# A change to a kernel

A Trainium2 kernel in raw Bass for eight cores. Each change is traced through the code before it is run; then its result is given, and at the end why.

## The inputs

From the reference program:

~~~python
D_MODEL = 1024
BATCH = 1
SEQ = 1024
DEPTH = 1
CHUNK = 64
N_META = 16
N_HEADS = 8
HEAD_DIM = 64
V_HEAD_DIM = 2 * HEAD_DIM
QK_COLS = N_HEADS * 2 * HEAD_DIM
ATTN_WIDTH = N_HEADS * V_HEAD_DIM
ROPE_DIMS = HEAD_DIM // 4
ROPE_THETA = 500000.0
Q_BLOCK = 128
NEG_INF = -1e30
CONV_WIDTH = D_MODEL
CONV_K = 31
SPLIT_IDX = [QK_COLS, 2 * QK_COLS, 2 * QK_COLS + ATTN_WIDTH,
             2 * QK_COLS + ATTN_WIDTH + 2 * CONV_WIDTH]
IN_COLS = 2 * QK_COLS + ATTN_WIDTH + 2 * CONV_WIDTH + 2 * D_MODEL
PEER_HEADS = 8
PEER_KEYS = 128
PEER_N = PEER_KEYS * PEER_KEYS
PEER_DKEY = 256
PEER_TOPK = 16
PEER_TOKEN_BLOCK = 128
LN_EPS = 1e-5
DEEPNORM_ALPHA = (2 * DEPTH) ** 0.25
DEEPNORM_BETA = (8 * DEPTH) ** -0.25
kernel_name = "hybrid_diffattn_conformer_peer_block"
~~~

The reference program's inputs, by name, type and shape, before any split over the cores:

~~~text
x: float32 [1, 1024, 1024]
meta: float32 [16, 1024]
ln_in_g: float32 [1024]
ln_in_b: float32 [1024]
w_in: float32 [1, 1024, 7168]
b_in: float32 [1, 7168]
lambda_q1: float32 [1, 64]
lambda_k1: float32 [1, 64]
lambda_q2: float32 [1, 64]
lambda_k2: float32 [1, 64]
subln_g: float32 [1, 128]
w_attn_proj: float32 [1, 1024, 1024]
dw_kernel: float32 [1, 31, 1024]
dw_bias: float32 [1, 1024]
conv_ln_g: float32 [1, 1024]
conv_ln_b: float32 [1, 1024]
w_conv_proj: float32 [1, 1024, 1024]
b_conv_proj: float32 [1, 1024]
w_out: float32 [1, 1024, 1024]
b_out: float32 [1, 1024]
ln1_g: float32 [1, 1024]
ln1_b: float32 [1, 1024]
peer_wq: float32 [1, 1024, 2048]
peer_subkeys: float32 [1, 8, 2, 128, 128]
peer_u: float32 [1, 16384, 1024]
peer_v: float32 [1, 16384, 1024]
ln2_g: float32 [1, 1024]
ln2_b: float32 [1, 1024]
~~~

## The kernel

This version passes the check below. Parts that the changes do not touch are left out, as marked.

~~~python
import math
import concourse.bass as bass
from concourse import mybir
F32 = mybir.dt.float32
F32R = mybir.dt.float32r
U32 = mybir.dt.uint32
ACT = mybir.ActivationFunctionType
ALU = mybir.AluOpType
AX = mybir.AxisListType
CORES = 8
P = 128
D = 1024
KD = D // P
T = 1024
M = 16
L = T + M
CHUNK = 64
HEADS = 8
HD = 64
ROT = HD // 8
TAPS = 31
PAD = TAPS - 1
K = 16
KEYS = 128
HALF = 4
TILES = T // P + 1
BANK = 512
LN_EPS = 1e-5
ALPHA = 2.0 ** 0.25
LAM_INIT = 0.8 - 0.6 * math.exp(0.0)
LOWEST = -3.0e38
O_LIMIT = 1.6e18
MASKED = -1e30
OWN = PAD
META = PAD + T
COLS = PAD + L
C_QKV = 0
C_GLU = C_QKV + 12
C_QKV2 = C_GLU + 16
C_FILL = C_QKV2 + 12
FILL_GROUPS = [("gate", 0), ("gate", 1), ("conv", 0), ("gate", 2), ("conv", 1), ("gate", 3)]
C_ATTN = C_FILL + 4 * len(FILL_GROUPS)
C_OUT = C_ATTN + 8
C_QUERY = C_OUT + 8
C_U = C_QUERY + 16
C_V = C_U + 128
CHUNKS = C_V + 128
UGROUPS = 32
SEARCH = 2
PICKS = 29
CANDS = 4 * K + (K - 4) * 4
BATCH = 4
BATCHES = P // BATCH
GATES = [32 + 13 * b // 5 for b in range(BATCHES)]
COEFS = 120
WHOLE = [C_ATTN + x for x in (0, 1, 4, 5)] + [C_OUT + x for x in (4, 5, 6, 7)] + list(range(C_U + SEARCH + 4, C_U + SEARCH + 29))
BATCHES = P // BATCH
RUNS = [0, C_ATTN, C_U, C_V]
SPOTS = [(0, 1, 2, 3, 10, 11, 12, 13, 14, 15), (0, 1, 2, 3, 10, 11, 12, 13, 14, 15, 18, 19, 20, 21),
         (0, 1, 2, 3, 10, 11, 12, 13, 14), (0, 1, 2, 3, 10, 11, 12, 13, 14, 16, 17)]
HIGHS = [(4, 5, 6, 7, 8, 9)] * 2 + [(4, 5, 6, 7, 8)] * 2
LENT = {16: C_V - 1, 17: C_V - 1, 18: C_FILL + 16, 19: C_FILL + 16, 20: C_FILL + 16, 21: C_FILL + 16}
SLOTS = 22
# ... lines 64 to 81 left out
class Chain:
    def __init__(self, eng, sem):
        self.eng, self.sem, self.n = eng, sem, 0
    def mark(self, ins):
        ins.then_inc(self.sem, 1)
        self.n += 1
        return self.n
    def then(self, ins):
        self.eng.wait_ge(self.sem, self.mark(ins))
def row(ap, n=P):
    return ap.rearrange("(o d) -> o d", o=1).to_broadcast([n, ap.shape[0]])
def tile_cols(t):
    if t == TILES - 1:
        return META, M
    return OWN + t * P, P
def encoder_block(nc, A, out):
    def sem(name):
        return nc.alloc_semaphore(name=name)
    base = 16512
    def place(name, shape, at, dt=F32):
        return nc.alloc_sbuf_tensor_at(name, shape, dt, offset=base + at)
    KB = 1024
    identity = place("identity", [P, P], 0)
    X = 512 + 64 * KB
    TAIL = X + 128 * KB
    HT = COLS * KD * 4
    KT = X + 2 * HT
    VA = KT + HALF * L * 4
# ... lines 110 to 113 left out
    W = VA + TILES * BANK * 4
    h_own = place("h_own", [P, D], W)
    UP = W + 4 * KB
    u_pad = place("u_pad", [P, KD, PAD + P], UP)
    YC = UP + KD * (PAD + P) * 4
    y_conv = place("y_conv", [P, KD, P], YC)
    MK = YC + 4 * KB
    kmask = place("kmask", [P, L], MK, F32R)
    PR = MK + L * 4
# ... lines 123 to 125 left out
    part_slot = [place(f"part{j}", [P, D], x, F32R) for j, x in enumerate(slot_at)]
    ring = Ring()
    WT = PR + 2 * L * 4
    wT = place("wT", [P, TILES, P], WT)
    QT = WT + TILES * P * 4
    qT = place("qT", [P, HALF, P], QT)
    o_all = place("o_all", [P, HEADS, P], QT + 2 * KB)
    SM = QT + 6 * KB + 64
    xin = place("xin", [P, 2, D], VA)
    xn = place("xn", [P, 2, D], VA + 8 * KB)
    ln_g = place("ln_g", [P, D], UP)
    ln_b = place("ln_b", [P, D], UP + 4 * KB)
    k_tok = place("k_tok", [P, 2, BANK], PR)
    rot = place("rot", [P, 4, 8, ROT], PR + 4 * KB)
    glu_t = place("glu_t", [P, 2, PAD + P], YC)
    glu_a = place("glu_a", [P, 2, PAD + P], YC + 1280)
    glu_parts = place("glu_parts", [P, 2, PAD + P], YC + 2560)
    prod = [place("prod0", [P, 4, P], PR + 5 * KB), place("prod1", [P, 4, P], QT + 4 * KB)]
    mask_raw = place("mask_raw", [P, L], QT + 2 * KB)
    qk_bias = place("qk_bias", [P, D], WT)
    def beside(name, r):
        return place(name, [P, BANK], (X + r * COLS * 4 + 640 + 31) // 32 * 32)
    tg = [beside(f"tg{g}", KD + g) for g in range(4)]
    cd = [beside(f"cd{f}", KD + 4 + f) for f in range(2)]
    v_bias = [beside(f"v_bias{f}", KD + 6 + f) for f in range(2)]
# ... lines 151 to 165 left out
    G = X + 64 * KB
# ... lines 167 to 197 left out
    at = SM
    def small(name, shape, dt=F32):
        nonlocal at
        n = 4
        for x in shape[1:]:
            n *= x
        h = place(name, shape, at, dt)
        at += (n + 31) // 32 * 32
        return h
# ... lines 207 to 217 left out
    lam = small("lam", [P, 6])
    sub_g = small("sub_g", [P, 2])
    stats = small("stats", [P, 2, 6])
    mv = small("mv", [P, 2, 2])
    std = small("std", [P, 2, 2])
    negmax = small("negmax", [P, 2])
    sums = small("sums", [P, 2, 2])
    rr = small("rr", [P, 2, 2])
    o_ms = small("o_ms", [P, 5, HEADS])
    iota = small("iota", [P, KEYS])
    eps = small("eps", [P, 1])
    ln_sum = small("ln_sum", [P, 2, 3])
    PS = nc.alloc_psum_tensor("ps", [P, 8, BANK], F32)
    raw_in = [sem(f"raw_in{j}") for j in range(SLOTS)]
    hi_made, lo_made, used = sem("hi_made"), sem("lo_made"), sem("used")
    first_in, rope_in, mask_in, param_in = sem("first_in"), sem("rope_in"), sem("mask_in"), sem("param_in")
    qkb_in, vb_in = sem("qkb_in"), sem("vb_in")
    x_first = [sem("x_first0"), sem("x_first1")]
    x_in = [sem("x_in0"), sem("x_in1")]
    x_used, ln_var, ln_std, ln_xn = sem("x_used"), sem("ln_var"), sem("ln_std"), sem("ln_xn")
    ln_tr, ln_hi, ln_lo = sem("ln_tr"), sem("ln_hi"), sem("ln_lo")
    chain, act_chain, eps_set = sem("chain"), sem("act_chain"), sem("eps_set")
    halved, mask_made, lam_sum, lam_exp = sem("halved"), sem("mask_made"), sem("lam_sum"), sem("lam_exp")
    glu_copied, glu_sum, glu_ev, u_done, u_masked = sem("glu_copied"), sem("glu_sum"), sem("glu_ev"), sem("u_done"), sem("u_masked")
    tap_done, conv_done = sem("tap_done"), sem("conv_done")
# ... lines 243 to 252 left out
    m_done, m_tr, m_hi, m_lo, m_late = (sem("m_" + x) for x in ("done", "tr", "hi", "lo", "late"))
    o_late = sem("o_late")
    ln1_in, r_var, r_std, h1_done = (sem(x) for x in ("ln1_in", "r_var", "r_std", "h1_done"))
    h_tr, h_hi, h_lo, h_all = (sem("h_" + x) for x in ("tr", "hi", "lo", "all"))
    sub_in = sem("sub_in")
    qy_ev, qy_tr, qy_tev, qy_s, qy_sev = (sem("qy_" + x) for x in ("ev", "tr", "tev", "s", "sev"))
    cv_found, cv_exp, picked, p_tr, p_ev = (sem(x) for x in ("cv_found", "cv_exp", "picked", "p_tr", "p_ev"))
    ge, g_mm, g_ev = (sem(x) for x in ("ge", "g_mm", "g_ev"))
    hot_dve, hot_act, hot_bare = (sem(x) for x in ("hot_dve", "hot_act", "hot_bare"))
    vt, cf_done, ch, cl = sem("vt"), sem("cf_done"), sem("ch"), sem("cl")
    ln2_in, f_first, f_var, f_std = (sem(x) for x in ("ln2_in", "f_first", "f_var", "f_std"))
    f_done, f_out = sem("f_done"), sem("f_out")
    ATTN_ORDER = (2, 3, 0, 1, 6, 7, 4, 5)
    OUT_ORDER = (0, 1, 4, 5, 2, 3, 6, 7)
    def chunk_source(i):
        if C_ATTN <= i < C_OUT:
            return A["weights"][C_ATTN + ATTN_ORDER[i - C_ATTN]]
        if C_OUT <= i < C_QUERY:
            return A["weights"][C_OUT + OUT_ORDER[i - C_OUT]]
        if i < C_U:
            return A["weights"][i]
        return A["u"][i - C_U] if i < C_V else A["v"][i - C_V]
    def hi(i):
        return part_slot[ring.hi[i]][:, :]
    def lo(i):
        return part_slot[ring.lo[i]][:, :]
    def raw(i):
        return raw_slot[ring.raw[i]][:, :]
    five = PS[:, 0:5, :].rearrange("p b c -> p (b c)")
    S = [five[:, 0:L], five[:, 5 * BANK - L:5 * BANK]]
    REST = L - 2 * BANK
    KEY_RUNS = [[(0, BANK), (BANK, BANK), (2 * BANK, REST)], [(REST, BANK), (REST + BANK, BANK), (0, REST)]]
    W_AT = [(5, j * P) for j in range(4)] + [(6, P + j * P) for j in range(3)] + [(5, 0), (5, P)]
    W_RUNS = [(0, 4), (4, 3), (7, 2)]
    AHEAD = (2, 2)
    FILL = 7
    def fill_bank(g):
        return FILL if g < len(FILL_GROUPS) - 1 else 4
    def glu_bank(x):
        return W_AT[0][0] if x % 4 == 1 else FILL
    def half_tiles(bank, f, n=P):
        return PS[:, bank, :].rearrange("p (k c) -> p k c", k=4)[:, :, 0:n]
    LN_ROWS = [P] * 8 + [PAD + M]
    def ln_cols(j):
        if j < TILES - 1:
            return [(0, P, OWN + j * P)]
        return [(0, PAD, 0), (PAD, M, META)]
    def meta_part(j, c0):
        return j == TILES - 1 and c0 == META
    def ln_bank(f):
        return 6 + f
    def scaled_by_act(b):
        return b % 3 != 2
    def batch_count(b):
        return len([x for x in range(b + 1) if scaled_by_act(x) == scaled_by_act(b)])
    def fused(x):
        return x % 8 in (3, 6)
    def taps_until(u):
        return 4 * u if u <= TILES else 4 * TILES + 5 * (u - TILES)
    def qkv_first(half):
        return C_QKV2 if half else C_QKV
    def qkv_done(eng, half, u):
        first = qkv_first(half)
        if u == 0:
            eng.wait_ge(used, first + 4)
        elif u == TILES:
            eng.wait_ge(used, first + 8)
        elif u == 2 * TILES:
            eng.wait_ge(used, first + 12)
        else:
            eng.wait_ge(pj, half * 16 + (u if u < TILES else u - 1))
    def unit_bank(u):
        return 5 if u == 2 * TILES else u % 4
    def unit_tile(u):
        return 0 if u == 0 else (u - 1) % TILES
    with nc.Block() as block:
        @block.sync
        def _(sp):
            sp.dma_start(xin[:, 0, :], A["x"][0]).then_inc(x_first[0], 16)
            for dst, src in ((ln_g[:, :], row(A["ln_in_g"])), (ln_b[:, :], row(A["ln_in_b"])),
                             (identity[:, :], A["identity"])):
                sp.dma_start(dst, src).then_inc(first_in, 16)
            in_values = min(i for i in range(CHUNKS) if ring.raw[i] >= 18)
            for i in range(CHUNKS):
                if i == in_values:
                    sp.wait_ge(at_o, HEADS)
                if ring.raw_before[i] is not None:
                    sp.wait_ge(used, ring.raw_before[i] + 1)
                sp.dma_start(raw(i), chunk_source(i)).then_inc(raw_in[ring.raw[i]], 16)
                if i == 1:
                    sp.dma_start(xin[:, 1, :], A["x"][1]).then_inc(x_first[1], 16)
            sp.wait_ge(vt, 8)
            sp.dma_start(ln2_g[:, :], row(A["ln2_g"])).then_inc(ln2_in, 16)
            sp.dma_start(ln2_b[:, :], row(A["ln2_b"])).then_inc(ln2_in, 16)
            for f in range(2):
                w = slice(f * BANK, f * BANK + BANK)
                sp.wait_ge(f_done, f + 1)
                sp.dma_start(out[:, w], final[:, w]).then_inc(f_out, 16)
            sp.wait_ge(f_out, 32)
        @block.gpsimd
        def _(pool):
            for dst, src in ((cos_t[:, :, :], A["rope_cos"]), (sin_t[:, :, :], A["rope_sin"])):
                pool.dma_start(dst, src).then_inc(rope_in, 16)
            for j in range(2, TILES):
                pool.wait_ge(x_used, j - 1)
                if j < TILES - 1:
                    pool.dma_start(xin[:, j % 2, :], A["x"][j]).then_inc(x_in[j % 2], 16)
                else:
                    pool.dma_start(xin[0:PAD + M, j % 2, :], A["halo_meta"]).then_inc(x_in[j % 2], 16)
                if j == 2:
                    pool.dma_start(qk_bias[:, :], row(A["qk_bias"][0])).then_inc(qkb_in, 16)
            for dst, src in ((mask_raw[:, :], A["kmask"]), (qsel_raw[:, :], A["qsel"])):
                pool.dma_start(dst, src).then_inc(mask_in, 16)
            for dst, src in ((chan[:, :, :], A["chan"]), (taps[:, :, :], A["taps"]), (hmask[:, :], A["hmask"]),
                             (lamv[:, 0, :], row(A["lambda_q1"])), (lamv[:, 1, :], row(A["lambda_k1"])),
                             (lamv[:, 2, :], row(A["lambda_q2"])), (lamv[:, 3, :], row(A["lambda_k2"])),
                             (sub_g[:, 0:1], A["subln_col"]), (iota[:, :], A["iota"])):
                pool.dma_start(dst, src).then_inc(param_in, 16)
            pool.wait_ge(at_o, HALF)
            pool.dma_start(qk_bias[:, :], row(A["qk_bias"][1])).then_inc(qkb_in, 16)
            pool.wait_ge(used, C_FILL)
            def bias_rows(dst, name, halves, count):
                for g, half_row in zip(halves, dst):
                    pool.dma_start(half_row[:, :], row(A[name][g * BANK:g * BANK + BANK])).then_inc(count, 16)
            bias_rows(tg, "gate_bias", range(4), tgb_in)
            for dst, name, count in ((cd, "b_conv_proj", cdb_in), (v_bias, "v_bias", vb_in), (out_bias, "b_out", ln1_in),
                                     (ln1_g, "ln1_g", ln1_in), (ln1_b, "ln1_b", ln1_in)):
                bias_rows(dst, name, range(2), count)
            pool.wait_ge(used, C_OUT + 6)
            pool.dma_start(sub[:, :, :], A["subkeys"]).then_inc(sub_in, 16)
        @block.tensor
        def _(pe):
            def three(dst, w_hi, w_lo, x_hi, x_lo, first, last):
                nc.tensor.matmul(dst, w_hi, x_hi, start=first, stop=False)
                nc.tensor.matmul(dst, w_hi, x_lo, start=False, stop=False)
                return nc.tensor.matmul(dst, w_lo, x_hi, start=False, stop=last)
            def project(dst, x_hi, x_lo, first_chunk, quarters=range(4), halves=None):
                for q in quarters:
                    c = first_chunk + q
                    if halves is not None and q % 2 == 0:
                        pe.wait_ge(halves, q // 2 + 1)
                    pe.wait_ge(lo_made, ring.made[c])
                    for e in range(2):
                        k = 2 * q + e
                        w = slice(e * BANK, e * BANK + BANK)
                        ins = three(dst, x_hi[:, k, :], x_lo[:, k, :], hi(c)[:, w], lo(c)[:, w], k == 0, k == KD - 1)
                    ins.then_inc(used, 1)
            def whole(dst, xs, c, first, last):
                pe.wait_ge(raw_in[ring.raw[c]], ring.landed[c])
                for e in range(2):
                    ins = nc.tensor.matmul(dst, xs[e], raw(c)[:, e * BANK:e * BANK + BANK], start=first and e == 0,
                                           stop=last and e == 1)
                ins.then_inc(used, 1)
            def turn_half(src, f, banks, done, count):
                pe.wait_ge(done, f + 1)
                for k in range(4):
                    ins = nc.tensor.transpose(PS[:, banks[f], k * P:k * P + P],
                                              src[:, (4 * f + k) * P:(4 * f + k + 1) * P], identity[:, :])
                ins.then_inc(count, 1)
            def turn(src, banks, count):
                for f in range(2):
                    for k in range(4):
                        ins = nc.tensor.transpose(PS[:, banks[f], k * P:k * P + P],
                                                  src[:, (4 * f + k) * P:(4 * f + k + 1) * P], identity[:, :])
                    ins.then_inc(count, 1)
            def turn_ln(j):
                n = LN_ROWS[j]
                src = h_own[:, :] if j == 0 else xn[:, j % 2, :]
                pe.wait_ge(ln_xn, j + 1)
                if j:
                    pe.wait_ge(ln_lo, 2 * j)
                for f in range(2):
                    for k in range(4):
                        ins = nc.tensor.transpose(PS[:, ln_bank(f), k * P:k * P + n],
                                                  src[0:n, (4 * f + k) * P:(4 * f + k + 1) * P], identity[0:n, 0:n])
                    ins.then_inc(ln_tr, 1)
            pe.wait_ge(first_in, 48)
            def glu_piece(x):
                n = PAD + P
                if x % 4 == 1:
                    if x > 1:
                        pe.wait_ge(at_wt, 3 * (x // 4))
                elif x:
                    pe.wait_ge(glu_copied, x - 1 if x % 4 == 2 else x)
                bank = glu_bank(x)
                c = C_GLU + x
                pe.wait_ge(lo_made, ring.made[c])
                both = PS[:, bank, 0:2 * n].rearrange("p (s t) -> p s t", s=2)
                for k in range(KD):
                    w = slice(k * P, k * P + P)
                    if k == KD - 1:
                        nc.tensor.matmul(PS[:, bank, 0:n], lo(c)[:, w], hT_hi[:, k, 0:n], start=False, stop=False)
                    ins = nc.tensor.matmul(both, hi(c)[:, w], hT[:, :, k, 0:n], start=k == 0, stop=k == KD - 1)
                    if k < KD - 1:
                        nc.tensor.matmul(PS[:, bank, 0:n], lo(c)[:, w], hT_hi[:, k, 0:n], start=False, stop=False)
                ins.then_inc(used, 1)
            own_hi, own_lo = (x[:, :, OWN:OWN + P] for x in (hT_hi, hT_lo))
            def branch_piece(x):
                g, q = divmod(x, 4)
                conv = FILL_GROUPS[g][0] == "conv"
                if g == len(FILL_GROUPS) - 1:
                    pe.wait_ge(at_ex, 4 * HALF)
                elif g and q == 0:
                    pe.wait_ge(ga_ev, g)
                if conv and q == 0:
                    pe.wait_ge(z_lo, 2)
                project(PS[:, fill_bank(g), :], zT_hi if conv else own_hi, zT_lo if conv else own_lo, C_FILL + 4 * g,
                        [q])
            def stacked(bank, k, w_hi, w_lo):
                both, high_rows = metaT[:, k, :], metaT[:, k, 0:M]
                if k == KD - 1:
                    nc.tensor.matmul(PS[0:M, bank, :], high_rows, w_lo, start=False, stop=False)
                ins = nc.tensor.matmul(PS[0:3 * M, bank, :], both, w_hi, start=k == 0, stop=k == KD - 1)
                if k < KD - 1:
                    ins = nc.tensor.matmul(PS[0:M, bank, :], high_rows, w_lo, start=False, stop=False)
                return ins
# ... lines 469 to 495 left out
            def turn_qk(half, u):
                _, n = tile_cols(unit_tile(u))
                pe.wait_ge(qk_rope, half * 10 + u + 1)
                if u >= 2:
                    pe.wait_ge(tk_ev, half * 10 + u - 1)
                for h in range(HALF):
                    ins = nc.tensor.transpose(PS[:, 4 + u % 2, h * P:h * P + n], k_tok[0:n, u % 2, h * P:h * P + P],
                                              identity[0:n, 0:n])
                ins.then_inc(tk, 1)
            def scores(half, h):
                g = half * HALF + h
                def run(m, i, at, last):
                    r = slice(m * HD, m * HD + HD)
                    c, n = KEY_RUNS[m][i]
                    if at == 0:
                        nc.tensor.matmul(S[m][:, c:c + n], qT[r, h, :], kT[r, h, c:c + n], start=True, stop=False)
                        return
                    ins = nc.tensor.matmul(S[m][:, c:c + n], qsel[r, :], kmask[r, c:c + n], start=False, stop=True)
                    if last is not None:
                        ins.then_inc(last, 1)
# ... lines 516 to 542 left out
            def sum_values(half, h):
                g = half * HALF + h
                for j in range(TILES):
                    if j == 0:
                        pe.wait_ge(at_wt, 3 * g + 2)
                    elif j == W_RUNS[2][0]:
                        pe.wait_ge(at_wt, 3 * g + 3)
                    n = P if j < TILES - 1 else M
                    ins = nc.tensor.matmul(PS[:, 6, 0:P], wT[0:n, j, :], v_sb[0:n, j, h * P:h * P + P],
                                           start=(j == 0), stop=(j == TILES - 1))
                ins.then_inc(at_o, 1)
# ... lines 554 to 614 left out
            def early(dst, x_hi, x_lo, first_chunk, first, last):
                for e in range(2):
                    c = first_chunk + e
                    pe.wait_ge(lo_made, ring.made[c])
                    for y in range(2):
                        k, w = 2 * e + y, slice(y * BANK, y * BANK + BANK)
                        ins = three(dst, x_hi[:, k, :], x_lo[:, k, :], hi(c)[:, w], lo(c)[:, w], first and k == 0,
                                    last and k == 3)
                    ins.then_inc(used, 1)
            def late(dst, x, first_chunk, first, last):
                for e in range(2):
                    whole(dst, [x[:, 2 * e + y, :] for y in range(2)], first_chunk + e, first and e == 0, last and e == 1)
# ... lines 627 to 643 left out
            def turn_query(g):
                pe.wait_ge(qy_ev, g + 1)
                if g >= 2:
                    pe.wait_ge(qy_tev, g - 1)
                for j in range(4):
                    ins = nc.tensor.transpose(PS[:, 2 + g % 2, j * P:j * P + P], q_tok[:, g % 2, j * P:j * P + P],
                                              identity[:, :])
                ins.then_inc(qy_tr, 1)
            def score_query(g):
                pe.wait_ge(qy_tev, g + 1)
                if g >= 2:
                    pe.wait_ge(qy_sev, g - 1)
                for j in range(4):
                    ins = nc.tensor.matmul(PS[:, 4 + g % 2, j * P:j * P + P], qyT[:, g % 2, j, :],
                                           sub[:, 4 * g + j, :], start=True, stop=True)
                ins.then_inc(qy_s, 1)
# ... lines 660 to 668 left out
            def gate_batch(b):
                pe.wait_ge(hot_act if scaled_by_act(b) else hot_dve, batch_count(b))
                if b >= 2:
                    pe.wait_ge(g_ev, b - 1)
                for x in range(BATCH):
                    ins = nc.tensor.matmul(PS[:, b % 2, x * P:x * P + P], hot2[:, b % 2, x, :], hot1[:, b % 2, x, :],
                                           start=True, stop=True)
                ins.then_inc(g_mm, 1)
            def turn_act(b):
                pe.wait_ge(ge, b + 1)
                if b == 0:
                    pe.wait_ge(p_ev, 1)
                if b >= 2:
                    pe.wait_ge(cf_done, b - 1)
                for j in range(4):
                    ins = nc.tensor.transpose(PS[:, 2 + b % 2, j * P:j * P + P],
                                              act_tab[:, (4 * b + j) * P:(4 * b + j + 1) * P], identity[:, :])
                ins.then_inc(vt, 1)
# ... lines 687 to 710 left out
            def second(i, f):
                b, j = divmod(i, 4)
                c = C_V + i
                pe.wait_ge(lo_made, ring.made[c])
                w = slice(f * BANK, f * BANK + BANK)
                return three(PS[:, 4 + f, :], c_hi[:, b % 2, j, :], c_lo[:, b % 2, j, :], hi(c)[:, w], lo(c)[:, w],
                             i == 0, i == KEYS - 1)
            for b in range(KEYS // 4):
                if 2 <= b + 1 < KEYS // 4:
                    turn_act(b + 1)
                pe.wait_ge(cl, b + 1)
                for i in range(4 * b, 4 * b + 4):
                    if i < KEYS - 2:
                        second(i, 0)
                        second(i, 1).then_inc(used, 1)
            second(KEYS - 2, 0)
            second(KEYS - 1, 0).then_inc(f_first, 1)
            for i in (KEYS - 2, KEYS - 1):
                second(i, 1).then_inc(used, 1)
        @block.scalar
        def _(act):
            made = 0
            def high(upto):
                nonlocal made
                for i in range(made, min(upto, CHUNKS)):
                    if i in WHOLE:
                        continue
                    act.wait_ge(raw_in[ring.raw[i]], ring.landed[i])
                    if ring.parts_before[i] is not None:
                        act.wait_ge(used, ring.parts_before[i] + 1)
                    nc.scalar.activation(hi(i), raw(i), ACT.Copy).then_inc(hi_made, 1)
                made = max(made, min(upto, CHUNKS))
            c = Chain(act, act_chain)
            def ln_moments(j):
                n, u = LN_ROWS[j], j % 2
                act.wait_ge(x_in[u], 16 * (j // 2))
                act.wait_ge(ln_tr, 2 * (j - 1))
                total, shift, square = (ln_sum[0:n, u, x:x + 1] for x in range(3))
                c.then(nc.scalar.activation(xn[0:n, u, :], xin[0:n, u, :], ACT.Identity, accum_out=total))
                nc.scalar.activation(mv[0:n, u, 0:1], total, ACT.Copy, scale=1.0 / D)
                c.then(nc.scalar.activation(shift, total, ACT.Copy, scale=-1.0 / D))
                c.then(nc.scalar.activation(xn[0:n, u, :], xin[0:n, u, :], ACT.Square, bias=shift, accum_out=square))
                nc.scalar.activation(std[0:n, u, 1:2], square, ACT.Sqrt, bias=eps[0:n, :],
                                     scale=1.0 / D).then_inc(ln_std, 1)
            def root(j):
                act.wait_ge(ln_var, j + 1)
                n, u = LN_ROWS[j], j % 2
                nc.scalar.activation(std[0:n, u, 1:2], std[0:n, u, 0:1], ACT.Sqrt).then_inc(ln_std, 1)
            def high_ln(j):
                for f in range(2):
                    act.wait_ge(ln_tr, 2 * j + f + 1)
                    for r0, n, c0 in ln_cols(j):
                        dst = metaT[:, 4 * f:4 * f + 4, 0:M] if meta_part(j, c0) else hT_hi[:, 4 * f:4 * f + 4, c0:c0 + n]
                        ins = nc.scalar.activation(dst, half_tiles(ln_bank(f), f)[:, :, r0:r0 + n], ACT.Copy)
                    ins.then_inc(ln_hi, 1)
            def high_turned(dst, banks, turned, count, scale=1.0, halves=range(2)):
                for f in halves:
                    act.wait_ge(turned, f + 1)
                    nc.scalar.activation(dst[:, 4 * f:4 * f + 4, :], half_tiles(banks[f], f), ACT.Copy,
                                         scale=scale).then_inc(count, 1)
            def glu_out(j):
                act.wait_ge(glu_sum, 2 * j + 1)
                nc.scalar.activation(glu_t[:, j % 2, :], glu_t[:, j % 2, :], ACT.Tanh,
                                     scale=0.5).then_inc(glu_ev, 1)
# ... lines 775 to 782 left out
                        act.wait_ge(conv_done, 2 * (k - 2) + q + 1)
                    for y in range(4):
                        j = 4 * q + y
                        src = u_pad[:, j, k:k + P]
                        if k == 0:
                            ins = nc.scalar.activation(y_conv[:, j, :], src, ACT.Identity, bias=chan[:, 2, j:j + 1],
                                                       scale=taps[:, j, 0:1])
                        else:
                            ins = nc.scalar.activation(prod[q][:, y, :], src, ACT.Copy, scale=taps[:, j, k:k + 1])
                    ins.then_inc(tap_done, 1)
                taken = max(taken, min(upto, 2 * TAPS))
            root(0)
            high(1)
            high_ln(0)
            high(2)
            root(1)
            high(4)
            act.wait_ge(eps_set, 1)
            ln_moments(2)
            def qk_copy(half, u):
                c0, n = tile_cols(unit_tile(u))
                act.wait_ge(tk, half * 10 + u + 1)
                src = half_tiles(4 + u % 2, 0, n)
                if u == 0:
                    nc.scalar.activation(qT[:, :, :], src, ACT.Copy, scale=HD ** -0.5).then_inc(tk_ev, 1)
                else:
                    nc.scalar.activation(kT[:, :, c0 - OWN:c0 - OWN + n], src, ACT.Copy).then_inc(tk_ev, 1)
            def v_copy(half, u):
                t = unit_tile(u)
                _, n = tile_cols(t)
                qkv_done(act, half, u)
                nc.scalar.activation(v_sb[0:n, t, :], PS[0:n, unit_bank(u), :],
                                     ACT.Copy).then_inc(v_meta if t == TILES - 1 else v_ev, 1)
            def exp_map(half, h, m):
                g = half * HALF + h
                if m == 0:
                    act.wait_ge(at_mx, 2 * g + 2)
                    act.wait_ge(at_mix, g)
                    if g >= 2:
                        act.wait_ge(at_rr, g - 1)
                else:
                    act.wait_ge(at_tr, 3 * g)
                nc.scalar.activation(prob[:, m, :], S[m], ACT.Exp, bias=negmax[:, m:m + 1],
                                     accum_out=sums[:, g % 2, m:m + 1]).then_inc(at_ex, 1)
            def weights_copy(g, runs):
                for b in runs:
                    j0, count = W_RUNS[b]
                    act.wait_ge(at_tr, 3 * g + b + 1)
                    bank, at = W_AT[j0]
                    full = count if b < 2 else count - 1
                    ins = nc.scalar.activation(wT[:, j0:j0 + full, :].rearrange("p j t -> p (j t)"),
                                               PS[:, bank, at:at + full * P], ACT.Copy)
                    if b == 2:
                        bank, at = W_AT[TILES - 1]
                        ins = nc.scalar.activation(wT[0:M, TILES - 1, :], PS[0:M, bank, at:at + P], ACT.Copy)
                    ins.then_inc(at_wt, 1)
            def gate_out(x):
                kind, g = FILL_GROUPS[x]
                if kind == "gate":
                    act.wait_ge(ga_ev, x + 1)
                    nc.scalar.activation(tg[g][:, :], tg[g][:, :], ACT.Tanh, scale=0.5).then_inc(ga_th, 1)
            def squares(f):
                act.wait_ge(o_biased, f + 1)
                nc.scalar.activation(o_sq[:, 1, :, :], o_all[:, f * HALF:f * HALF + HALF, :], ACT.Square,
                                     scale=2.0 ** -70).then_inc(o_small, 1)
            for half in range(2):
# ... lines 849 to 853 left out
                for u in range(2 * TILES + 1):
# ... lines 855 to 866 left out
                    if half == 1 and u == 2 * TILES:
                        for f in range(2):
                            act.wait_ge(y_tr, f + 1)
                            nc.scalar.activation(y_tok[:, f * BANK:f * BANK + BANK], PS[:, 6 + f, :],
                                                 ACT.Copy).then_inc(y_ev, 1)
                    if u >= 10:
                        v_copy(half, u)
                    if half:
                        tap_products(taps_until(u))
                    elif u == TILES + 2:
                        act.wait_ge(mask_in, 32)
                        nc.scalar.activation(kmask[:, :], mask_raw[:, :], ACT.Copy).then_inc(mask_made, 1)
                        nc.scalar.activation(qsel[:, :], qsel_raw[:, :], ACT.Copy).then_inc(mask_made, 1)
                if half == 0:
                    act.wait_ge(lam_sum, 1)
                    nc.scalar.activation(lam[:, 0:2], lam[:, 0:2], ACT.Exp).then_inc(lam_exp, 1)
                    act.wait_ge(halved, 1)
                else:
                    act.wait_ge(y_var, 1)
                    nc.scalar.activation(std[:, 0, 1:2], std[:, 0, 0:1], ACT.Sqrt).then_inc(y_std, 1)
                high(fill + 4)
                exp_map(half, 0, 0)
# ... lines 889 to 896 left out
                for h in range(HALF):
# ... lines 898 to 911 left out
                    elif h == 0:
                        act.wait_ge(used, C_FILL)
                        for f in range(2):
                            act.wait_ge(z_s, f + 1)
                            nc.scalar.activation(zT_hi[:, 4 * f:4 * f + 4, :], z[:, 4 * f:4 * f + 4, :],
                                                 ACT.Copy).then_inc(z_hi, 1)
                    elif h == 1:
                        squares(0)
                    if half:
                        gate_out(h)
                    act.wait_ge(at_o, g + 1)
                    nc.scalar.activation(o_all[:, g, :], PS[:, 6, 0:P], ACT.Copy, scale=rr[:, g % 2, 0:1]).then_inc(at_oev, 1)
            high(C_FILL + 22)
            squares(1)
# ... lines 926 to 931 left out
            act.wait_ge(o_tr, 2)
            nc.scalar.activation(oT_late[:, :, :], half_tiles(7, 1), ACT.Copy, scale=sub_g[:, 1:2]).then_inc(o_late, 1)
            high(C_ATTN + 4)
            gate_out(len(FILL_GROUPS) - 1)
# ... lines 936 to 938 left out
            act.wait_ge(m_tr, 2)
            nc.scalar.activation(mT_late[:, :, :], half_tiles(3, 1), ACT.Copy, scale=0.5).then_inc(m_late, 1)
            high(C_QUERY + 2)
            act.wait_ge(r_var, 1)
            nc.scalar.activation(std[:, 0, 1:2], std[:, 0, 0:1], ACT.Sqrt).then_inc(r_std, 1)
            high_turned(h1T_hi, (6, 7), h_tr, h_hi)
            def query_copy(g):
                act.wait_ge(used, C_QUERY + 4 * g + 4)
                if g >= 2:
                    act.wait_ge(qy_tr, g - 1)
                nc.scalar.activation(q_tok[:, g % 2, :], PS[:, g % 2, :], ACT.Copy).then_inc(qy_ev, 1)
            def turned_copy(g):
                act.wait_ge(qy_tr, g + 1)
                if g >= 2:
                    act.wait_ge(qy_s, g - 1)
                nc.scalar.activation(qyT[:, g % 2, :, :], half_tiles(2 + g % 2, 0), ACT.Copy).then_inc(qy_tev, 1)
            def score_copy(g):
                act.wait_ge(qy_s, g + 1)
                nc.scalar.activation(s[:, 4 * g:4 * g + 4, :], half_tiles(4 + g % 2, 0), ACT.Copy).then_inc(qy_sev, 1)
            for g in range(4):
                high(C_QUERY + 4 * g + 8)
                if g == 0:
                    act.wait_ge(h_lo, 2)
                    nc.scalar.activation(h1T[:, :, :], PS[:, 6:8, :].rearrange("p f (k t) -> p (f k) t", t=P),
                                         ACT.Copy).then_inc(h_all, 1)
                query_copy(g)
                if g >= 1:
# ... lines 966 to 968 left out
            def scale_hots(b):
                act.wait_ge(hot_bare, batch_count(b))
                for x in range(BATCH):
                    y = BATCH * b + x
                    ins = nc.scalar.activation(hot2[:, b % 2, x, :], hot2[:, b % 2, x, :], ACT.Copy,
                                               scale=picks[:, 2, y:y + 1])
                ins.then_inc(hot_act, 1)
            def gate_copy(b):
                act.wait_ge(g_mm, b + 1)
                t = BATCH * b
                nc.scalar.activation(gate_tab[:, :, t:t + BATCH], PS[:, b % 2, :].rearrange("p (t a) -> p a t", t=BATCH),
                                     ACT.Copy).then_inc(g_ev, 1)
            def high_coef(b):
                act.wait_ge(cf_done, b + 1)
                if b >= 2:
                    act.wait_ge(used, C_V + 4 * (b - 1))
                nc.scalar.activation(c_hi[:, b % 2, :, :], gate_tab[:, 4 * b:4 * b + 4, :], ACT.Copy).then_inc(ch, 1)
            for i in range(C_V - C_U):
                n, q = divmod(i, 4)
# ... lines 988 to 1000 left out
                elif i == PICKS:
                    act.wait_ge(p_tr, 1)
                    nc.scalar.activation(picks[:, :, :].rearrange("p j t -> p (j t)"), PS[:, 2, 0:3 * P],
                                         ACT.Copy).then_inc(p_ev, 1)
                elif i in (COEFS + 2, COEFS + 5):
                    high_coef((i - COEFS) // 4)
# ... lines 1007 to 1014 left out
            act.wait_ge(f_var, 1)
            nc.scalar.activation(std[:, 0, 1:2], std[:, 0, 0:1], ACT.Sqrt).then_inc(f_std, 1)
        @block.vector
        def _(dve):
            c = Chain(dve, chain)
            made = 0
            def low(upto):
                nonlocal made
                for i in range(made, min(upto, CHUNKS)):
                    if i in WHOLE:
                        continue
                    dve.wait_ge(hi_made, ring.made[i])
                    nc.vector.tensor_tensor(lo(i), raw(i), hi(i).bitcast(F32),
                                            ALU.subtract).then_inc(lo_made, 1)
                made = max(made, min(upto, CHUNKS))
            def moments(x, n, u, count):
                nc.vector.bn_stats(stats[0:n, 0, :], x[0:n, 0:BANK])
                c.then(nc.vector.bn_stats(stats[0:n, 1, :], x[0:n, BANK:D]))
                variance(n, u, count)
            def variance(n, u, count):
                c.then(nc.vector.bn_aggr(mv[0:n, u, :], stats[0:n, :, :].rearrange("p a b -> p (a b)")))
                nc.vector.tensor_scalar(std[0:n, u, 0:1], mv[0:n, u, 1:2], LN_EPS, None, ALU.add).then_inc(count, 1)
            def norm(j):
                n, u = LN_ROWS[j], j % 2
                dst = h_own[:, :] if j == 0 else xn[0:n, u, :]
                if j < 2:
                    dve.wait_ge(x_first[u], 16)
                    moments(xin[:, u, :], n, u, ln_var)
                    if j == 0:
                        dve.wait_ge(first_in, 48)
                else:
                    dve.wait_ge(ln_std, j + 1)
                nc.vector.scalar_tensor_tensor(dst, xin[0:n, u, :], mv[0:n, u, 0:1], ln_g[0:n, :], ALU.subtract,
                                               ALU.mult).then_inc(x_used, 1)
                dve.wait_ge(ln_std, j + 1)
                c.then(nc.vector.reciprocal(std[0:n, u, 1:2], std[0:n, u, 1:2]))
                dve.wait_ge(x_used, j + 1)
                nc.vector.scalar_tensor_tensor(dst, dst, std[0:n, u, 1:2], ln_b[0:n, :], ALU.mult,
                                               ALU.add).then_inc(ln_xn, 1)
            def low_ln(j):
                for f in range(2):
                    dve.wait_ge(ln_hi, 2 * j + f + 1)
                    for r0, n, c0 in ln_cols(j):
                        ks = slice(4 * f, 4 * f + 4)
                        src, dst = hT_hi[:, ks, c0:c0 + n], hT_lo[:, ks, c0:c0 + n]
                        if meta_part(j, c0):
                            src, dst = metaT[:, ks, 0:M], metaT[:, ks, 2 * M:3 * M]
                        ins = nc.vector.tensor_tensor(dst, half_tiles(ln_bank(f), f)[:, :, r0:r0 + n],
                                                      src.bitcast(F32), ALU.subtract)
                    ins.then_inc(ln_lo, 1)
            def low_turned(dst, high_part, banks, high_made, count, scale, halves=range(2)):
                for f in halves:
                    k = slice(4 * f, 4 * f + 4)
                    dve.wait_ge(high_made, f + 1)
                    nc.vector.scalar_tensor_tensor(dst[:, k, :], half_tiles(banks[f], f), scale,
                                                   high_part[:, k, :].bitcast(F32), ALU.mult,
                                                   ALU.subtract).then_inc(count, 1)
            def glu_add(x):
                j, value = divmod(x, 2)
# ... lines 1074 to 1084 left out
            def glu_mix(j):
                dve.wait_ge(glu_ev, j + 1)
                dve.wait_ge(glu_sum, 2 * j + 2)
                nc.vector.scalar_tensor_tensor(u_pad[:, j, :], glu_t[:, j % 2, :], 1.0, glu_a[:, j % 2, :], ALU.add,
                                               ALU.mult).then_inc(u_done, 1)
# ... lines 1090 to 1095 left out
                        dve.wait_ge(conv_done, 2 * (k - 2) + q + 1)
                    if fused(x):
                        for j in range(4 * q, 4 * q + 4):
                            ins = nc.vector.scalar_tensor_tensor(y_conv[:, j, :], u_pad[:, j, k:k + P],
                                                                 taps[:, j, k:k + 1], y_conv[:, j, :], ALU.mult,
                                                                 ALU.add)
                    else:
                        dve.wait_ge(tap_done, len([z for z in range(x + 1) if not fused(z)]))
                        y = y_conv[:, 4 * q:4 * q + 4, :]
                        ins = nc.vector.tensor_tensor(y, y, prod[q][:, :, :], ALU.add)
                    ins.then_inc(conv_done, 1)
                taken = max(taken, min(upto, 2 * TAPS))
            nc.vector.memset(eps[:, :], LN_EPS).then_inc(eps_set, 1)
            nc.vector.memset(metaT[:, :, M:2 * M].bitcast(F32), 0.0)
            norm(0)
            low(1)
            low_ln(0)
            low(2)
            norm(1)
            low(4)
            def qk_out(half, u):
                t = unit_tile(u)
                _, n = tile_cols(t)
                done = half * 10 + u
                qkv_done(dve, half, u)
# ... lines 1121 to 1139 left out
            def maxima(half, h):
                g = half * HALF + h
                dve.wait_ge(at_s, 2 * g + 2)
                for m in range(2):
                    nc.vector.tensor_reduce(negmax[:, m:m + 1], S[m], AX.X, ALU.max, negate=True).then_inc(at_mx, 1)
            def mix(half, h):
                g = half * HALF + h
                dve.wait_ge(at_ex, 2 * g + 2)
                if g >= 2:
                    dve.wait_ge(at_oev, g - 1)
                c.then(nc.vector.reciprocal(rr[:, g % 2, :], sums[:, g % 2, :]))
                nc.vector.scalar_tensor_tensor(rr[:, g % 2, 1:2], rr[:, g % 2, 1:2], sums[:, g % 2, 0:1], lam[:, 5:6],
                                               ALU.mult, ALU.mult).then_inc(at_rr, 1)
                dve.wait_ge(at_rr, g + 1)
                nc.vector.scalar_tensor_tensor(prob[:, 1, :], prob[:, 1, :], rr[:, g % 2, 1:2], prob[:, 0, :],
                                               ALU.mult, ALU.add).then_inc(at_mix, 1)
            def branch_add(x):
                kind, g = FILL_GROUPS[x]
                dst = tg[g] if kind == "gate" else cd[g]
                dve.wait_ge(tgb_in, 64)
                dve.wait_ge(cdb_in, 32)
                dve.wait_ge(used, C_FILL + 4 * x + 4)
                nc.vector.tensor_tensor(dst[:, :], PS[:, fill_bank(x), :], dst[:, :], ALU.add).then_inc(ga_ev, 1)
# ... lines 1163 to 1175 left out
            for half in range(2):
# ... lines 1177 to 1232 left out
                for h in range(HALF):
# ... lines 1234 to 1244 left out
                    if half == 1 and h == 0:
                        for f in range(2):
                            k = slice(4 * f, 4 * f + 4)
                            dve.wait_ge(z_hi, f + 1)
                            nc.vector.tensor_tensor(zT_lo[:, k, :], z[:, k, :], zT_hi[:, k, :].bitcast(F32),
                                                    ALU.subtract).then_inc(z_lo, 1)
                    if half == 1 and h == 1:
                        mean_squares(0)
# ... lines 1253 to 1327 left out
            low(C_QUERY + 20)
            def best_eight(vals, src, rows):
                for x in rows:
                    ins = nc.vector.max(vals[:, x, 0:8], src[:, x, :])
                c.then(ins)
            def index_and_drop(vals, idx, src, left, rows):
                for x in rows:
                    nc.vector.max_index(idx[:, x, 0:8], vals[:, x, 0:8], src[:, x, :])
                    ins = nc.vector.match_replace(left[:, x, :], vals[:, x, 0:8], src[:, x, :], LOWEST)
                c.then(ins)
            def next_eight(vals, left, rows):
                for x in rows:
                    ins = nc.vector.max(vals[:, x, 8:16], left[:, x, :])
                c.then(ins)
            def index_next(vals, idx, left, rows):
                for x in rows:
                    ins = nc.vector.max_index(idx[:, x, 8:16], vals[:, x, 8:16], left[:, x, :])
                c.then(ins)
            e4 = eq[:, :, :].rearrange("p (h k) a -> p h k a", h=HEADS)
            def search(x):
# ... lines 1348 to 1372 left out
                elif x == 21:
                    nc.vector.tensor_tensor(pick[:, 2, :, :], cv[:, :, :], cv[:, :, 0:1].to_broadcast([P, HEADS, K]),
                                            ALU.subtract).then_inc(cv_found, 1)
                    nc.vector.tensor_copy(at_pos[:, 0, :, :], ci[:, :, :])
                    nc.vector.tensor_scalar(cab[:, 0, :, :], ci[:, :, :], 4, None, ALU.logical_shift_right)
# ... lines 1378 to 1411 left out
                def ones(j):
                    return (iota[:, :].unsqueeze(1).to_broadcast([P, BATCH, KEYS]),
                            picks[:, j, t].unsqueeze(2).to_broadcast([P, BATCH, KEYS]), ALU.is_equal)
# ... lines 1415 to 1423 left out
            def coef(b):
                dve.wait_ge(vt, b + 1)
                g4 = gate_tab[:, 4 * b:4 * b + 4, :]
                nc.vector.tensor_tensor(g4, half_tiles(2 + b % 2, 0), g4, ALU.mult).then_inc(cf_done, 1)
            def low_coef(b):
                dve.wait_ge(ch, b + 1)
                nc.vector.tensor_tensor(c_lo[:, b % 2, :, :], gate_tab[:, 4 * b:4 * b + 4, :],
                                        c_hi[:, b % 2, :, :].bitcast(F32), ALU.subtract).then_inc(cl, 1)
# ... lines 1432 to 1479 left out
    def f(name):
        a = np.asarray(inputs[name])
        return a if name in ("x", "meta", "ln_in_g", "ln_in_b") else a[0]
    def moving(w):
        n = w.shape[1] // BANK
        return w.reshape(4, 2, P, n, BANK).transpose(3, 0, 2, 1, 4).reshape(n * 4, P, 2 * BANK)
    def stationary(w):
        n = w.shape[1] // P
        return w.reshape(KD, P, n, P).transpose(2, 1, 0, 3).reshape(n, P, KD * P)
    def col(v):
        return v.reshape(-1, P).T
# ... lines 1491 to 1532 left out
        before = flat[core * P - PAD:core * P] if core else np.concatenate([meta[:PAD - M], meta])
# ... lines 1534 to 1540 left out
        def rope(fn):
            return np.ascontiguousarray(fn(angles).astype(np.float32)[where].reshape(TILES, P, ROT).transpose(1, 0, 2))
# ... lines 1543 to 1548 left out
def kernel(**inputs):
# ... lines 1550 to 1554 left out
    args = {name: nc.dram_tensor(f"in_{name}", a.shape, mybir.dt.from_np(a.dtype), kind="ExternalInput").ap()
            for name, a in cores[0].items()}
    out = nc.dram_tensor("out", (P, D), F32, kind="ExternalOutput").ap()
# ... lines 1558 to 1562 left out
~~~

## The check

Each version is built for the chip and then run in the instruction-level simulator with its race detector on. The run must end, and the outputs must be finite and agree with the reference within bounds. A version can fail by a data race, a semaphore race, a deadlock, NaN or inf, wrong values, a read of memory that it has not written, or a refusal by the build. The simulator fills memory that was never written with NaN and refuses most reads of bytes that still belong to an earlier tile.

## Change 1, to the kernel above

~~~diff
--- before.py
+++ after.py
@@ -135,6 +135,7 @@
     xn = place("xn", [P, 2, D], VA + 8 * KB)
     ln_g = place("ln_g", [P, D], UP)
     ln_b = place("ln_b", [P, D], UP + 4 * KB)
+    ln_rows = [place("ln_g_row", [1, D], YC), place("ln_b_row", [1, D], MK)]
     k_tok = place("k_tok", [P, 2, BANK], PR)
     rot = place("rot", [P, 4, 8, ROT], PR + 4 * KB)
     glu_t = place("glu_t", [P, 2, PAD + P], YC)
@@ -227,6 +228,7 @@
     iota = small("iota", [P, KEYS])
     eps = small("eps", [P, 1])
     ln_sum = small("ln_sum", [P, 2, 3])
+    ones = small("ones", [1, P])
     PS = nc.alloc_psum_tensor("ps", [P, 8, BANK], F32)
     raw_in = [sem(f"raw_in{j}") for j in range(SLOTS)]
     hi_made, lo_made, used = sem("hi_made"), sem("lo_made"), sem("used")
@@ -262,6 +264,8 @@
     vt, cf_done, ch, cl = sem("vt"), sem("cf_done"), sem("ch"), sem("cl")
     ln2_in, f_first, f_var, f_std = (sem(x) for x in ("ln2_in", "f_first", "f_var", "f_std"))
     f_done, f_out = sem("f_done"), sem("f_out")
+    ones_set, rows_spread, rows_copied = (sem(x) for x in ("ones_set", "rows_spread", "rows_copied"))
+    row_in = [sem("row_in0"), sem("row_in1")]
     ATTN_ORDER = (2, 3, 0, 1, 6, 7, 4, 5)
     OUT_ORDER = (0, 1, 4, 5, 2, 3, 6, 7)
     def chunk_source(i):
@@ -301,6 +305,8 @@
         return j == TILES - 1 and c0 == META
     def ln_bank(f):
         return 6 + f
+    def spread(i):
+        return PS[:, 2 + 2 * i:4 + 2 * i, :].rearrange("p b c -> p (b c)")
     def scaled_by_act(b):
         return b % 3 != 2
     def batch_count(b):
@@ -329,9 +335,6 @@
         @block.sync
         def _(sp):
             sp.dma_start(xin[:, 0, :], A["x"][0]).then_inc(x_first[0], 16)
-            for dst, src in ((ln_g[:, :], row(A["ln_in_g"])), (ln_b[:, :], row(A["ln_in_b"])),
-                             (identity[:, :], A["identity"])):
-                sp.dma_start(dst, src).then_inc(first_in, 16)
             in_values = min(i for i in range(CHUNKS) if ring.raw[i] >= 18)
             for i in range(CHUNKS):
                 if i == in_values:
@@ -426,7 +429,16 @@
                         ins = nc.tensor.transpose(PS[:, ln_bank(f), k * P:k * P + n],
                                                   src[0:n, (4 * f + k) * P:(4 * f + k + 1) * P], identity[0:n, 0:n])
                     ins.then_inc(ln_tr, 1)
-            pe.wait_ge(first_in, 48)
+            def spread_rows():
+                pe.wait_ge(ones_set, 1)
+                for i in range(2):
+                    pe.wait_ge(row_in[i], 16)
+                    for f in range(2):
+                        ins = nc.tensor.matmul(spread(i)[:, f * BANK:f * BANK + BANK], ones[:, :],
+                                               ln_rows[i][:, f * BANK:f * BANK + BANK], start=True, stop=True)
+                    ins.then_inc(rows_spread, 1)
+            spread_rows()
+            pe.wait_ge(first_in, 16)
             def glu_piece(x):
                 n = PAD + P
                 if x % 4 == 1:
@@ -729,6 +741,9 @@
                 second(i, 1).then_inc(used, 1)
         @block.scalar
         def _(act):
+            for i, src in enumerate(("ln_in_g", "ln_in_b")):
+                act.dma_start(ln_rows[i][:, :], row(A[src], 1)).then_inc(row_in[i], 16)
+            act.dma_start(identity[:, :], A["identity"]).then_inc(first_in, 16)
             made = 0
             def high(upto):
                 nonlocal made
@@ -792,7 +807,11 @@
                     ins.then_inc(tap_done, 1)
                 taken = max(taken, min(upto, 2 * TAPS))
             root(0)
+            act.wait_ge(x_used, 1)
+            nc.scalar.activation(ln_g[:, :], spread(0), ACT.Copy).then_inc(rows_copied, 1)
             high(1)
+            act.wait_ge(ln_xn, 1)
+            nc.scalar.activation(ln_b[:, :], spread(1), ACT.Copy).then_inc(rows_copied, 1)
             high_ln(0)
             high(2)
             root(1)
@@ -1041,15 +1060,20 @@
                     dve.wait_ge(x_first[u], 16)
                     moments(xin[:, u, :], n, u, ln_var)
                     if j == 0:
-                        dve.wait_ge(first_in, 48)
+                        dve.wait_ge(rows_spread, 1)
+                    else:
+                        dve.wait_ge(rows_copied, 2)
                 else:
                     dve.wait_ge(ln_std, j + 1)
-                nc.vector.scalar_tensor_tensor(dst, xin[0:n, u, :], mv[0:n, u, 0:1], ln_g[0:n, :], ALU.subtract,
+                nc.vector.scalar_tensor_tensor(dst, xin[0:n, u, :], mv[0:n, u, 0:1],
+                                               spread(0) if j == 0 else ln_g[0:n, :], ALU.subtract,
                                                ALU.mult).then_inc(x_used, 1)
                 dve.wait_ge(ln_std, j + 1)
                 c.then(nc.vector.reciprocal(std[0:n, u, 1:2], std[0:n, u, 1:2]))
                 dve.wait_ge(x_used, j + 1)
-                nc.vector.scalar_tensor_tensor(dst, dst, std[0:n, u, 1:2], ln_b[0:n, :], ALU.mult,
+                if j == 0:
+                    dve.wait_ge(rows_spread, 2)
+                nc.vector.scalar_tensor_tensor(dst, dst, std[0:n, u, 1:2], spread(1) if j == 0 else ln_b[0:n, :], ALU.mult,
                                                ALU.add).then_inc(ln_xn, 1)
             def low_ln(j):
                 for f in range(2):
@@ -1105,6 +1129,7 @@
                         ins = nc.vector.tensor_tensor(y, y, prod[q][:, :, :], ALU.add)
                     ins.then_inc(conv_done, 1)
                 taken = max(taken, min(upto, 2 * TAPS))
+            nc.vector.memset(ones[:, :], 1.0).then_inc(ones_set, 1)
             nc.vector.memset(eps[:, :], LN_EPS).then_inc(eps_set, 1)
             nc.vector.memset(metaT[:, :, M:2 * M].bitcast(F32), 0.0)
             norm(0)
~~~

### Trace

1. The hunks, in order.
 - Placement: `ln_rows`, two `[1, D]` rows, one at `YC` and one at `MK`.
 - Small area: `ones`, `[1, P]`, 512 bytes.
 - Semaphores: `ones_set`, `rows_spread`, `rows_copied`, `row_in[0..1]`.
 - Helper: `spread(i)`, PSUM banks 2-3 for i=0 and 4-5 for i=1.
 - Sync queue: loses the three `first_in` DMAs.
 - PE: `spread_rows()` comes first, then `first_in` is awaited at 16 instead of 48.
 - Scalar: three DMAs at the head and two PSUM-to-SBUF copies around `high(1)`.
 - Vector: `norm` reads `spread` for j=0 and waits `rows_copied` for j=1.
 - Vector: a memset of `ones`.

2. Addresses, without base. HT = 1070*32 = 34240, X = 66048, KT = 134528, VA = 151168, W = 169600, UP = 173696, YC = UP + 5056 = 178752, MK = 182848, PR = 187008. `ln_g` is UP to UP+4096. `ln_b` is UP+4096 to UP+8192 = 181888, so it covers YC to YC+3136. The row at YC (178752 to 182848) is therefore overlapped by `ln_b` on partition 0. The row at MK ends at 186944, inside `kmask` (4160 bytes).

3. Does the `ln_b` copy destroy `ln_g_row` before PE has read it? The copy follows `act.wait_ge(ln_xn, 1)`. `ln_xn` 1 comes from the second `scalar_tensor_tensor` of norm(0), issued after `dve.wait_ge(rows_spread, 2)`. `rows_spread` 1 and 2 ride on the last matmul of each row, and the Trainium skill's tensor-engine page says matmuls start and complete in program order. All four reads are then over. The DMA write into the row is before them through `row_in[0]`. The overlap is ordered.

4. Other users of those bytes. `glu_t`, `glu_a`, `glu_parts` and `y_conv` lie at YC, as `ln_b` itself does, so they had to come after the last norm on the vector engine in any case; `glu_add` is partly unseen. `kmask` is written by scalar at `u == TILES + 2`, after that engine's own wait on `ln_xn` 1, hence after PE read `ln_b_row`. Could weight chunks land there? `SPOTS[0]` and `HIGHS[0]` use slots 0-15, and sixteen 4 KiB slots fit exactly between 512 and X; the slot addresses are in left-out lines. Slots from 18 wait for `at_o` in any case.

5. Startup cycle, by hand. Vector: memset `ones` (ones_set 1), eps, metaT, norm(0) waits `x_first[0]` 16, moments, ln_var 1, waits rows_spread 1. PE: waits ones_set 1 and row_in[0] 16, whose DMA stands at the head of the scalar queue behind nothing; rows_spread reaches 1, then 2. Scalar: root(0) needs ln_var 1 and gives ln_std 1; then x_used 1, which vector gives after rows_spread 1. Copy, rows_copied 1. high(1) needs only raw chunk 0. Vector meanwhile has ln_std 1, rows_spread 2, gives ln_xn 1. Scalar copies `ln_b`, rows_copied 2. PE passes first_in 16, turns tile 0 with ln_xn 1; high_ln(0) gets ln_tr; low(1) has hi_made 1; low_ln(0) follows. norm(1): ln_var 2, then rows_copied 2 already given; scalar goes high(2), root(1), ln_std 2. No wait points backwards.

6. PSUM sharing between vector and scalar. Scalar reads banks 2-3 after x_used 1, when vector's read of them has completed; vector then reads 4-5. Scalar reads 4-5 after ln_xn 1. PE's tile-0 transposes are in 6-7. The PSUM page's collision rule (two engines, one bank and quadrant) is not met here.

7. Can PE write banks 2-5 while scalar still copies? `qkv_unit` is left out, so its waits are not visible. `unit_bank(0)` is 0 and `unit_bank(1)` is 1; bank 2 first serves unit 2, tile 1. `qkv_done` for u=0 is `used` at first+4, so unit 0 consumes chunks 0 to 3, and it likely waits `lo_made` for each, as `project` does. Chunks 2 and 3 are made by `low(4)`, which the vector queue issues after norm(1), and norm(1) has waited `rows_copied` 2. So unit 0 ends only after both copies. `turn_qk(0, 0)` writes bank 4 after `qk_rope` 1, from `qk_out`, later still on the vector queue. Tile 1 moreover needs `turn_ln(1)`, gated by ln_xn 2. Every printed path to banks 2-5 leads through norm(1).

8. Removed waits. `first_in` 48 covered `ln_g`, `ln_b` and identity. Identity is now the sole incrementer, 16, awaited by PE before any transpose; scalar and vector do not read it in printed lines. norm(1) reads `ln_g` and `ln_b` after rows_copied 2; norms 2 to 8 follow on the same engine. Values 1 and 2 of `rows_copied` come from one engine in order, and each row DMA has its own semaphore, so no wait can be met by a mixture. `x_first` and `x_in` are untouched.

9. Legality. `ones` as stationary `[1, 128]` and the row as moving `[1, 512]` give 128 x 512 fp32, one bank each: within the matmul limit. Each has `start=True, stop=True`, so stale written-bits are cleared. Contraction length 1 starts at partition 0 on both. The product 1.0*g equals the row broadcast. The vector op has `xin` or `h_own` in SBUF and one tensor in PSUM; the PSUM page allows at most one, and pointer scalars do not count. A PSUM view crossing banks is already what `S[0]` is for vector and scalar reads. `row(A[src], 1)` gives `[1, 1024]`, the row's shape. DMAs from the scalar queue are hardware DGE.

10. Name `ones`. The vector block also has `def ones(j)`. If that belonged to the block's own function, `memset(ones...)` would fail as an unbound local. It stands one level deeper than the block body, uses a per-batch `t`, and `hots` is listed as partly omitted, so it is local to that function, whose header is unseen.

11. Space. SM = WT (195328) + 4608 + 6144 + 64 = 206144; with base 16512 it is 222656. The skill gives 224 KiB = 229376, leaving 6720 bytes. Printed small tensors sum to 1024: lam 32, sub_g 32, stats 64, mv, std, negmax, sums and rr 160, o_ms 160, iota 512, eps and ln_sum 64. `ones` adds 512. Lines 207 to 217 are left out and the total cannot be formed; they would have to exceed 5184 bytes to overflow. Taps at 992 and lambda rows at 1024 are likely there, so some doubt remains.

12. Weighing. No printed line leads to a race, a cycle or wrong data. The riskiest new access is the scalar write of `ln_b` over `ln_g_row`, closed by `act.wait_ge(ln_xn, 1)` behind `dve.wait_ge(rows_spread, 2)`; next are PE's later writes to banks 2-5, closed by `dve.wait_ge(rows_copied, 2)` ahead of `low(4)`. The remaining doubt is the unseen small area. The forecast is a pass.

Verdict before the run: it passes the check (chance of passing: 84 in 100).

### Result

The version passed the check. It also gave the right result on a Trainium2 chip.

## Why change 1 passed

A near version failed with a semaphore race:

~~~text
SemaphoreRace: PE (I-961) waits for semaphore $236 rows_in >= 16, which can be met by Activation (I-5598) (incremented it to 16) and also by Activation (I-5599) (incremented it to 32): on hardware the wait may pass after either.
~~~

From that version to this one:

~~~diff
--- before.py
+++ after.py
@@ -265,5 +265,6 @@
     ln2_in, f_first, f_var, f_std = (sem(x) for x in ("ln2_in", "f_first", "f_var", "f_std"))
     f_done, f_out = sem("f_done"), sem("f_out")
-    ones_set, rows_in, rows_spread, rows_copied = (sem(x) for x in ("ones_set", "rows_in", "rows_spread", "rows_copied"))
+    ones_set, rows_spread, rows_copied = (sem(x) for x in ("ones_set", "rows_spread", "rows_copied"))
+    row_in = [sem("row_in0"), sem("row_in1")]
     ATTN_ORDER = (2, 3, 0, 1, 6, 7, 4, 5)
     OUT_ORDER = (0, 1, 4, 5, 2, 3, 6, 7)
@@ -432,5 +433,5 @@
                 pe.wait_ge(ones_set, 1)
                 for i in range(2):
-                    pe.wait_ge(rows_in, 16 * (i + 1))
+                    pe.wait_ge(row_in[i], 16)
                     for f in range(2):
                         ins = nc.tensor.matmul(spread(i)[:, f * BANK:f * BANK + BANK], ones[:, :],
@@ -741,6 +742,6 @@
         @block.scalar
         def _(act):
-            for dst, src in zip(ln_rows, ("ln_in_g", "ln_in_b")):
-                act.dma_start(dst[:, :], row(A[src], 1)).then_inc(rows_in, 16)
+            for i, src in enumerate(("ln_in_g", "ln_in_b")):
+                act.dma_start(ln_rows[i][:, :], row(A[src], 1)).then_inc(row_in[i], 16)
             act.dma_start(identity[:, :], A["identity"]).then_inc(first_in, 16)
             made = 0
~~~

The easiest place to break is the landing of the two row DMAs. Both start at the head of the scalar queue with no wait between them, and PE multiplies each row as soon as its count arrives. Here `row_in[i]` gives each DMA its own semaphore, so `pe.wait_ge(row_in[i], 16)` can be met only by all 16 counts of that row's DMA.

The near version put both DMAs on `rows_in` and waited for `16 * (i + 1)`. The message says that the wait for 16 can be met by the increment of Activation I-5598 or by that of I-5599. PE could then multiply by a row that has not landed. The DMA skill page states the rule: two DMAs in flight must not share a semaphore on which the earlier one is awaited alone, because the later one's counts can fill the earlier one's wait.

The other new orders hold by waits. The scalar copy into `ln_b` overwrites the row at `YC`, but it follows `act.wait_ge(ln_xn, 1)`, which vector gives only after `dve.wait_ge(rows_spread, 2)`, when PE has read both rows. `norm(1)` reads the copies after `dve.wait_ge(rows_copied, 2)`. `first_in` keeps one incrementer, the identity DMA.

The trace in hindsight. The forecast was right. Step 8 decided the place where the near version failed: "each row DMA has its own semaphore, so no wait can be met by a mixture". Step 3 closed the overlap at `YC`, and step 5 the startup order.

The remark in step 10 that "`hots` is listed as partly omitted" has no support: the printed text names only `scale_hots`. Steps 4, 7, 10 and 11 rested in part on left-out lines: slot addresses, `qkv_unit`, the header around `ones(j)`, and the small area. The pass settles the name and the space, since the version built, and shows no race at banks 2-5 or in the weight slots in the simulator. The chip run gave the right result.

To carry over. When loads are moved to a queue that starts several DMAs back to back, check that each load awaited on its own has its own semaphore, not a growing count on a shared one.
